# A change to a kernel

A Trainium2 kernel in raw Bass. Each change is traced through the code before it is run; then its result is given, and at the end why.

## The inputs

From the reference program:

~~~python
D_MODEL = 1024
BATCH = 1
SEQ = 1024
DEPTH = 1
DEC_BATCH = 8
DEC_SEQ = 16
PAST_LEN = 512
CHUNK = 64
N_MEM = 256
FOX_HEAD_DIM = 64
FOX_HEADS = D_MODEL // 128
FOX_WIDTH = FOX_HEADS * FOX_HEAD_DIM
POOL_WINDOWS = (2, 4, 8, 16)
POOL_GROUPS = 4
POOL_WIDTH = D_MODEL // 2
POOL_GROUP_DIM = POOL_WIDTH // POOL_GROUPS
POOL_HIST = 15
MEM_HEADS = 4
MEM_WIDTH = D_MODEL // 2
MEM_HEAD_DIM = MEM_WIDTH // MEM_HEADS
N_BRANCH = 3
D_FF = 4 * D_MODEL
Q_BLOCK = 128
EPS = 1e-6
FORGET_BIAS = 2.0
SPLIT_SIZES = (FOX_WIDTH, FOX_WIDTH, FOX_WIDTH, FOX_HEADS, POOL_WIDTH, MEM_WIDTH, N_BRANCH * D_MODEL)
IN_DIM = 3 * FOX_WIDTH + FOX_HEADS + POOL_WIDTH + MEM_WIDTH + N_BRANCH * D_MODEL
kernel_name = 'fox_pool_memory_hybrid_stream_step'
_drawn_inputs = setup_inputs
def setup_inputs(seed: int = 0) -> dict:
    key = jax.random.key(seed)
    ks = jax.random.split(key, 24)
    def nrm(k, shape, scale=1.0):
        return scale * jax.random.normal(k, shape, jnp.float32)
    D = D_MODEL
    return {
        'x_prompt': nrm(ks[0], (BATCH, SEQ, D)),
        'x_sample': nrm(ks[1], (DEC_BATCH, DEC_SEQ, D)),
        'mem_prompt': nrm(ks[2], (BATCH, N_MEM, D)),
        'cache_fox_k': nrm(ks[3], (DEPTH, DEC_BATCH, PAST_LEN, FOX_HEADS, FOX_HEAD_DIM)),
        'cache_fox_v': nrm(ks[4], (DEPTH, DEC_BATCH, PAST_LEN, FOX_HEADS, FOX_HEAD_DIM)),
        'cache_fox_logf': jax.nn.log_sigmoid(FORGET_BIAS + nrm(ks[5], (DEPTH, DEC_BATCH, PAST_LEN, FOX_HEADS), 0.5)),
        'cache_pool': nrm(ks[6], (DEPTH, DEC_BATCH, POOL_HIST, POOL_WIDTH)),
        'cache_mem_k': nrm(ks[7], (DEPTH, DEC_BATCH, N_MEM, MEM_HEADS, MEM_HEAD_DIM)),
        'cache_mem_v': nrm(ks[8], (DEPTH, DEC_BATCH, N_MEM, MEM_HEADS, MEM_HEAD_DIM)),
        'g_attn': 1.0 + nrm(ks[9], (DEPTH, D), 0.1),
        'w_in': nrm(ks[10], (DEPTH, D, IN_DIM), D ** -0.5),
        'b_f': FORGET_BIAS + nrm(ks[11], (DEPTH, FOX_HEADS), 0.1),
        'w_pool': nrm(ks[12], (DEPTH, POOL_GROUPS, POOL_GROUP_DIM, POOL_GROUP_DIM), POOL_GROUP_DIM ** -0.5),
        's_pool': 1.0 + nrm(ks[13], (DEPTH, POOL_WIDTH), 0.1),
        'g_mem': 1.0 + nrm(ks[14], (DEPTH, D), 0.1),
        'w_mkv': nrm(ks[15], (DEPTH, D, 2 * MEM_WIDTH), D ** -0.5),
        'w_br_fox': nrm(ks[16], (DEPTH, FOX_WIDTH, D), FOX_WIDTH ** -0.5),
        'w_br_pool': nrm(ks[17], (DEPTH, POOL_WIDTH, D), POOL_WIDTH ** -0.5),
        'w_br_mem': nrm(ks[18], (DEPTH, MEM_WIDTH, D), MEM_WIDTH ** -0.5),
        'w_out': nrm(ks[19], (DEPTH, D, D), D ** -0.5),
        'g_mlp': 1.0 + nrm(ks[20], (DEPTH, D), 0.1),
        'w_up': nrm(ks[21], (DEPTH, D, D_FF), D ** -0.5),
        'w_down': nrm(ks[22], (DEPTH, D_FF, D), D_FF ** -0.5),
        'g_final': 1.0 + nrm(ks[23], (D,), 0.1),
    }
def setup_inputs(seed=0):
    import zlib
    import numpy as np
    out = dict(_drawn_inputs(seed))
    spreads = {}
    factors = {}
    for name, (base, spread) in spreads.items():
        noise = np.random.default_rng([zlib.crc32(name.encode()), seed]).standard_normal(out[name].shape)
        drawn = base * np.exp(spread * noise) if base else spread * noise
        out[name] = __import__('jax').numpy.asarray(drawn.astype(out[name].dtype))
    for name, factor in factors.items():
        out[name] = (out[name] * factor).astype(out[name].dtype)
    return out
~~~

## The kernel

This version passes the check below. Parts that the changes do not touch are left out, as marked.

~~~python
from contextlib import ExitStack
from dataclasses import dataclass
import concourse.bass as bass
from concourse import mybir
ALU = mybir.AluOpType
ACT = mybir.ActivationFunctionType
F32 = mybir.dt.float32
F32R = mybir.dt.float32r
AX_X = mybir.AxisListType.X
P = 128
BIG = 2.0 ** 127
EPS = 1e-6
# ... lines 13 to 23 left out
def encoder_program(nc, x_prompt, x_sample, mem_prompt, cache_fox_k, cache_fox_v, cache_fox_logf, cache_pool,
# ... lines 25 to 29 left out
    SEQ = x_prompt.shape[1]
    NB, NQ = x_sample.shape[0], x_sample.shape[1]
    PAST = cache_fox_k.shape[2]
    FH, FD = cache_fox_k.shape[3], cache_fox_k.shape[4]
# ... lines 34 to 39 left out
    KT = D // P
    BT = FW // P
    QT = SEQ // P
# ... lines 43 to 79 left out
    def add(kind, i, j=0, src=None, kt=KT, blocks=3, halves=None, hi=0, c=-1):
        last = plan[-1] if plan else None
# ... lines 82 to 94 left out
    for g, ns in enumerate(((0, 1, 2), (3, 4, 5), (6, 7))):
        for n in ns:
            add("memkv", n, src=wmkv[:, :, (n % 2) * MH * MD + (n // 2) * P:(n % 2) * MH * MD + (n // 2 + 1) * P],
                blocks=1, halves=1)
# ... lines 99 to 177 left out
    with ExitStack() as ctx:
        def sem(name):
            return ctx.enter_context(nc.semaphore(name))
        ps = ctx.enter_context(nc.psum_tensor("ps", [P, 8, 512], F32))
# ... lines 182 to 184 left out
        def tensor(name, shape, at, dt=F32):
            size = 4
            for n in shape[1:]:
                size *= n
            assert at % 32 == 0 and at + size <= SIZE, (name, at, size)
            return nc.alloc_sbuf_tensor_at(name, shape, dt, offset=BASE + at)
# ... lines 191 to 195 left out
        A_AT, X_AT, W_AT = 0, 8 * KT * T, 8 * KT * T + 8 * BT * T
        C_AT = W_AT + 6 * 4 * KT * P
        A = parts("act", [P, KT, T], A_AT)
        X = parts("branch", [P, BT, T], X_AT)
        x_raw = tensor("branch_raw", [P, BT, T], X_AT + 4 * BT * T)
        w_raw = [tensor(f"w_raw{k}", [P, KT, P], W_AT + 4096 * k) for k in range(2)]
# ... lines 202 to 208 stand in the diff
        s_col = tensor("s_col", [P, BT], C_AT + 1696)
        g_col = tensor("g_col", [P, KT], C_AT + 1728)
        cnt_col = tensor("cnt_col", [P, 16], C_AT + 1760)
        small = tensor("small", [P, 20], C_AT + 1824)
        MX, NM, SUM, RC = [[small[:, 4 * i + k:4 * i + k + 1] for k in range(4)] for i in range(4)]
        PAD = small[:, 16:17]
        ident_2 = tensor("ident_2", [P, FD], C_AT + 1920, F32R)
        R_AT = C_AT + 2176
# ... lines 217 to 223 left out
        ME = [tensor(f"memn_{x}", [P, KT, NMEM], X_AT + 4 * T * (2 + BT * n), F32R) for n, x in enumerate(("hi", "lo"))]
# ... lines 225 to 233 left out
        f_cm = tensor("f_cm", [P, P], R2_AT + 28576)
# ... lines 235 to 244 left out
        fp = [tensor(f"fox_p{k}", [P, SEQ], R_AT + (4096 * k if k < 2 else 77312)) for k in range(3)]
        fpt = parts("fox_pt", [P, QT, 2 * P], R_AT + 8192)
        negc = tensor("fox_negc", [P, 2, SEQ], R_AT + 24576)
        fo = tensor("fox_o", [P, SEQ], R_AT + 32768)
# ... lines 249 to 251 left out
        fk = tensor("fox_k", [P, 2, SEQ], R2_AT + 16384, F32R)
        fv = tensor("fox_v", [P, QT, 4, FD], R2_AT + 24576, F32R)
        vf = tensor("fox_vf", [P, T], R2_AT + 32768)
        fot = tensor("fox_ot", [P, 2 * P], R3_AT + 13824)
# ... lines 256 to 258 left out
        QS = parts("qs", [P, BT, P], R3_AT + 5120)
        KS = parts("ks", [P, BT, P], R3_AT + 9216)
# ... lines 261 to 306 left out
        consts_made, consts_step, consts_in = sem("consts_made"), sem("consts_step"), sem("consts_in")
# ... lines 308 to 315 left out
        xn = group("xn", "squared", "rooted", "recip", "scaled", "turned", "hi", "done")
        fs = group("forget", "log", "turned", "tok", "cache_in", "new_in",
                   "cache_turned", "ext", "c", "cs", "c_stored", "stored", "b_in", "zero", "masks", "mask_sum")
        po = group("pool", "hist_in", "w_in", "w_hi", "w_lo", "hist_t", "clear", "hist", "u", "tail_t", "tail", "step",
                   "first", "pooled", "d_hi", "d_lo", "stored", "mix", "mix_hi", "mix_lo")
        LOG = {n: i + 1 for i, n in enumerate(("neg", "exp", "plus", "ln", "logf", "neg_logf"))}
        tok_full = sem("tok_full")
# ... lines 323 to 329 stand in the diff
        mg = group("merge", "added", "hi", "lo")
        prod_stored = [sem(f"prod_stored{k}") for k in range(2)]
        prev_in = [sem(f"prev_in{k}") for k in range(3)]
        me = group("mem", "in", "hi", "lo", "q_in0", "q_in1", "q_hi", "q_lo")
        xr = group("refill", "in", "hi", "lo")
        ou = group("out", "xtok_in0", "xtok_in1", "turned", "x", "hg_hi", "hg_lo", "sq", "acc", "summed",
                   "rooted", "rstd")
        ff = group("ffn", "a", "hi", "lo")
        fin = group("fin", "turned", "y")
        y_stored = [sem(f"y_stored{k}") for k in range(3)]
        lw = group("w_last", "in", "hi", "lo")
# ... lines 341 to 346 left out
        def cols(j):
            return slice(j * TB, (j + 1) * TB)
# ... lines 349 to 383 left out
        def split_lo(dve, c):
            if c >= len(weights):
                return
            kt = weights[c][1]
            dve.wait_ge(w_hi[c % 2], c // 2 + 1)
            nc.vector.tensor_tensor(W[c % 2][1][:, 0:kt, :], w_raw[c % 2][:, 0:kt, :],
# ... lines 390 to 397 stand in the diff
            return u[:, 16 + SEQ:UW].rearrange("p (b t) -> p b t", b=NB)
        def mix_bank(n):
            return ps[:, (0, 1, 4)[n % 3], 0:TB]
        def norm_tile(t):
            if t < NT:
                return A, slice(t * P, (t + 1) * P), g_x, (xp_rows[:, t, :] if t < QT else xs_rows)
            return ME, slice((t - NT) * P, (t - NT + 1) * P), g_m, mem_rows[:, t - NT, :]
# ... lines 405 to 409 left out
        def last_piece(q):
            return slice(q * D // 4, (q + 1) * D // 4)
# ... lines 412 to 429 left out
        def _(sp):
# ... lines 431 to 459 left out
            def forget(what):
# ... lines 461 to 473 left out
                if what == "cs":
                    sp.wait_ge(fs["cs"], 1)
                    sp.dma_start(negc_s.rearrange("(r q) c -> r q c", q=NQ),
                                 f_cs[:].unsqueeze(1).broadcast_to([NB * FH, NQ, PAST + NQ])).then_inc(fs["c_stored"], 16)
            def load_negc(p):
                if p:
                    sp.wait_ge(at_s["s_read"], 16 * p)
# ... lines 481 to 484 left out
                sp.dma_start(negc[:].rearrange("p h s -> p (h s)"),
                             negc_p[p].partition_broadcast(P)).then_inc(at_s["negc_in"], 16)
# ... lines 487 to 496 left out
            def load_bias(i):
                if i:
                    sp.wait_ge(sa["s_read"], i)
                sp.dma_start(sf["bias"][:], negc_s[i * FH * NQ:(i + 1) * FH * NQ, :]).then_inc(sa["bias_in"], 16)
            def fox(p, s):
                if s == 17 and p == BT - 1:
                    sp.wait_ge(at_s["t_over"], UNITS)
                    load_keys(samples[0], 0)
                if s == 18:
                    sp.wait_ge(at_s["o_done"], 8 * (p + 1))
                    sp.dma_start(o_fox[:, p, :], fo[:]).then_inc(at_s["o_stored"], 16)
                    if p == BT - 1:
                        sp.wait_ge(at_s["pv_over"], PAIRS)
# ... lines 510 to 573 left out
            def load_xtok(n):
# ... lines 575 to 578 left out
                cs = slice(n * P, (n + 1) * P)
                sp.dma_start(xtok[n % 2][:, 0:QT, :], xp_rows[:, :, cs]).then_inc(ou[f"xtok_in{n % 2}"], 16)
                sp.dma_start(xtok[n % 2][:, QT, :], xs_rows[:, cs]).then_inc(ou[f"xtok_in{n % 2}"], 16)
            def load_prev(m, n, j):
                i = 3 * n + j
                if i == 0 and m == 1:
                    sp.wait_ge(sa["s_over"], NB)
# ... lines 586 to 589 left out
            for s in plan[FIRST:]:
                for x in range(s.halves):
# ... lines 592 to 614 left out
                    if s.kind in ("memturn", "kturn", "vturn") or s.kind == "qm" and x % 2:
# ... lines 616 to 619 left out
                        cs = slice(s.i * P, (s.i + 1) * P)
                        if s.kind == "memturn":
                            cs = slice(s.i // 2 * P, (s.i // 2 + 1) * P)
                            sp.dma_start((mv_out if s.i % 2 else mk_out)[:, :, cs], buf[:, 0:MT, :]).then_inc(stored, 16)
                        elif s.kind == "qm":
                            sp.dma_start(mem_q[:, s.i, cols(j)], buf[:].rearrange("p t c -> p (t c)")).then_inc(stored, 16)
                        else:
                            big, rest = (kp_out, ks_out) if s.kind == "kturn" else (vp_out, vs_out)
                            tiles = min(3, QT - 3 * j)
                            sp.dma_start(big[:, 3 * j:3 * j + tiles, cs], buf[:, 0:tiles, :]).then_inc(stored, 16)
                            if j == 2:
                                sp.dma_start(rest[:, cs], buf[:, 2, :]).then_inc(stored, 16)
# ... lines 632 to 650 left out
            for t in range(NT):
                sp.wait_ge(fin["y"], t + 1)
                dst = yp_rows[:, t, :] if t < QT else y_sample.rearrange("b q d -> (b q) d")
                sp.dma_start(dst, y_t[t % 3][:]).then_inc(y_stored[t % 3], 16)
# ... lines 655 to 661 left out
        def _(pool):
# ... lines 663 to 669 left out
            nc.gpsimd.affine_select(out=ident[:], in_=ident[:], compare_op=ALU.not_equal, fill=1.0, base=0,
                                    pattern=[[-1, P]], channel_multiplier=1).then_inc(consts_made, 1)
# ... lines 672 to 675 left out
            then_next(nc.gpsimd.memset(f_cm[:], 0.0))
            nc.gpsimd.affine_select(out=f_cm[:], in_=f_cm[:], compare_op=ALU.is_ge, fill=-BIG, base=0,
# ... lines 678 to 684 left out
            def head_blocks(a):
                mine = a.b["block"]
                then_next(nc.gpsimd.memset(mine[:], 1.0))
                view = mine[:].rearrange("p (h d) -> p h d", h=a.heads)
                then_next(nc.gpsimd.affine_select(out=view, in_=view, compare_op=ALU.is_ge, fill=0.0, base=0,
                                                  pattern=[[-NQ, a.heads], [0, 512 // a.heads]],
                                                  channel_multiplier=1))
# ... lines 692 to 698 stand in the diff
            pool.wait_ge(at_s["o_stored"], 16 * BT)
            for i in range(NB):
                if i:
                    pool.wait_ge(sa["s_over"], i)
                for x in range(2):
# ... lines 704 to 710 left out
        def _(pe):
# ... lines 712 to 726 left out
            pe.wait_ge(consts_made, 1)
# ... lines 728 to 762 left out
            def mix(n):
                g, j = divmod(n, 3)
# ... lines 765 to 771 left out
                for i, (a, z) in enumerate(COMBOS):
                    last = nc.tensor.matmul(mix_bank(n), wp[a][:, g, :], X[z][:, g, cols(j)], start=(i == 0), stop=(i == 2))
                last.then_inc(po["mix"], 1)
            def fox(p, s):
                n = 16 * p
# ... lines 777 to 783 stand in the diff
                    for lo in range(0, keys, 512):
# ... lines 785 to 801 stand in the diff
                            last = nc.tensor.matmul(ps[:, 4, lo:2 * P], fv[:, x, 2 * h:2 * h + 2, :],
                                                    fpt[z][:, x, lo:2 * P], start=(x == 0 and z == 0),
                                                    stop=(x == blocks - 1 and z == 1))
                    last.then_inc(at_s["pv_over"], 1)
                def turn(u):
# ... lines 807 to 813 stand in the diff
                    scores(s)
                if s >= 4 and s % 2 == 0:
                    if s == 4:
                        emptied(pe, at["vturn", p, 0].b + 2)
                    values(s - 3)
                if 2 <= s <= 17:
                    turn(s - 2)
            def turn_keys(a, i, part):
                c = a.base + i
                if part == 0:
                    pe.wait_ge(sa["k_in"], 16 * (c + 1))
                    if i == 0 and a.new:
                        pe.wait_ge(at_s["s_read"], UNITS)
                    elif i == 0:
                        pe.wait_ge(at_s["exp"], UNITS + M_UNITS)
# ... lines 829 to 835 left out
            def sample(k, s):
                a, (i, part) = samples[k], divmod(s, 3)
                c, b = a.base + i, a.b
                def scores():
# ... lines 840 to 844 left out
                    if i and a.new:
                        pe.wait_ge(sa["s_read"], c)
# ... lines 847 to 849 left out
                    if i >= 2:
                        pe.wait_ge(sa["o_done"], c - 1)
                    elif i:
                        pass
                    elif a.new:
                        pe.wait_ge(at_s["pt_lo"], UNITS)
                    else:
                        pe.wait_ge(at_s["pt_lo"], UNITS + M_UNITS)
# ... lines 858 to 865 left out
                    last.then_inc(sa["s_over"], 1)
                def values():
# ... lines 868 to 877 left out
                    last.then_inc(sa["pv_over"], 1)
                def turned_out():
                    pe.wait_ge(sa["om"], c)
                    if i < NB:
                        pe.wait_ge(sa["s_read" if a.new else "exp"], c + 1)
# ... lines 883 to 886 left out
                def turn():
                    pe.wait_ge(sa["p_ready"], c + 1)
                    if i:
                        pe.wait_ge(sa["om"], c)
                    elif a.new:
                        pe.wait_ge(at_s["o_done"], PAIRS)
                    else:
                        pe.wait_ge(at_s["o_done"], PAIRS + M_PAIRS)
# ... lines 895 to 914 left out
            def mem(s):
                def scores(u):
# ... lines 917 to 919 left out
                    if u == 0:
                        pe.wait_ge(me["lo"], 3)
                    if u >= 2:
                        pe.wait_ge(at_s["exp"], UNITS + u - 1)
# ... lines 924 to 926 left out
                    last.then_inc(at_s["s_over"], 1)
                def values(u):
                    h, j = u // QT, u // 2
                    pe.wait_ge(at_s["pt_lo"], UNITS + u + 1)
                    if j:
                        pe.wait_ge(at_s["o_done"], PAIRS + j)
# ... lines 933 to 939 left out
                    last.then_inc(at_s["pv_over"], 1)
                def turn(u):
                    pe.wait_ge(at_s["p_ready"], UNITS + u + 1)
# ... lines 943 to 1023 left out
            def turned(s, x):
                b = s.b + x
                emptied(pe, b - 3)
                dst = bank(b)
# ... lines 1028 to 1048 left out
            for s in plan[FIRST:]:
                for x in range(s.halves):
# ... lines 1051 to 1057 left out
                    elif s.kind == "br":
                        if s.j == 0 and s.i == 0:
                            pe.wait_ge(po["mix_lo"], 3 * BT)
                        elif s.j == 0:
                            pe.wait_ge(xr["lo"], BT if s.i == 1 else 2 * BT + 1)
                            if s.i == 1:
                                pe.wait_ge(sa["o_done"], NB)
                        product(s, x, X, kt=BT)
                    elif s.kind == "out":
                        if s.i == 0:
                            pe.wait_ge(mg["lo"], 3 * (KT - 1) + j + 1)
# ... lines 1069 to 1075 left out
                    elif s.kind == "down":
                        if s.j == 0:
                            pe.wait_ge(ff["lo"], 3 * CH * s.i + 3 * (CH - 1) + j + 1)
# ... lines 1079 to 1084 left out
        def _(act):
            def stats(t):
                act.wait_ge(xi[t % 4], 16 * (t // 4 + 1))
                nc.scalar.activation(x_sq[:], x_in[t % 4][:], ACT.Square, accum_out=col(SUM, t)).then_inc(xn["squared"], 1)
# ... lines 1089 to 1091 left out
            def turned_hi(t):
                act.wait_ge(xn["turned"], t + 1)
                dst, tokens, _, _ = norm_tile(t)
                nc.scalar.activation(dst[0][:, :, tokens], norm_banks(t), ACT.Copy).then_inc(xn["hi"], 1)
# ... lines 1096 to 1116 left out
            act.wait_ge(consts_made, 1)
            nc.scalar.activation(col(RC, 3), eps_t[:], ACT.Sqrt)
# ... lines 1119 to 1145 left out
            def mix(n):
                g, j = divmod(n, 3)
# ... lines 1148 to 1152 left out
            def exponent(u, src, dst, scale):
                if u < UNITS:
                    act.wait_ge(at_s["s_read"], u + 1)
                else:
                    act.wait_ge(at_s["negmax"], u - UNITS + 1)
                    if u - UNITS >= 3:
                        act.wait_ge(at_s["t_over"], u - 2)
                bias = col(MX if u < UNITS else NM, u)
                nc.scalar.activation(dst, src, ACT.Exp, bias=bias, scale=scale,
                                     accum_out=col(SUM, u)).then_inc(at_s["exp"], 1)
            def turned_parts(u, dst, blocks):
# ... lines 1164 to 1170 stand in the diff
                nc.scalar.activation(p, p, ACT.Copy, scale=col(RC, u)).then_inc(at_s["p_ready"], 1)
# ... lines 1172 to 1180 stand in the diff
                    h = (s - 3) // QT
                    r, other = slice(FD * h, FD * (h + 1)), slice(FD * (1 - h), FD * (2 - h))
# ... lines 1183 to 1189 stand in the diff
                act.wait_ge(sa["ot_over"], NB)
                act.wait_ge(sa["v_lo"], NB)
                act.wait_ge(me["in"], 48)
                nc.scalar.activation(mk[0][:], mk_raw[:], ACT.Copy).then_inc(me["hi"], 1)
                queries_hi(0)
                nc.scalar.activation(mv[0][:], mv_raw[:], ACT.Copy).then_inc(me["hi"], 1)
                nc.scalar.activation(MQS[0][:], mqs_raw[:], ACT.Copy).then_inc(me["hi"], 1)
            def queries_hi(h):
                act.wait_ge(me[f"q_in{h % 2}"], 16 * (h // 2 + 1))
                if h >= 2:
                    act.wait_ge(at_s["s_over"], UNITS + QT * (h - 1))
                nc.scalar.activation(mq[h % 2][0][:], mq_raw[h % 2][:], ACT.Copy).then_inc(me["q_hi"], 1)
            def mem(s):
                u = UNITS + s
                if 1 <= s <= M_UNITS:
                    normalise(u - 1, mp[(s - 1) % 3][:])
                if s < M_UNITS and s % 2 == 0:
                    exponent(u, ps[:, s % 2, 0:NMEM], mp[s % 3][:], M_SCALE)
                if 2 <= s <= M_UNITS + 1:
                    turned_parts(u - 2, mpt, MT)
# ... lines 1210 to 1213 left out
            def keys_hi(a, i, part):
                c = a.base + i
                if i == 0 and part == 0:
                    act.wait_ge(at_s["pv_over"], PAIRS if a.new else PAIRS + M_PAIRS)
                elif part == 0:
                    act.wait_ge(sa["s_over"], c)
# ... lines 1220 to 1223 left out
            def sample(k, s):
                a, (i, part) = samples[k], divmod(s, 3)
                c, b = a.base + i, a.b
                p = b["p"][:, 0:a.width()]
                def out():
# ... lines 1229 to 1233 left out
                    else:
                        nc.scalar.activation(b["os"][:, :, (i - 1) * NQ:i * NQ], src, ACT.Copy).then_inc(sa["o_done"], 1)
                if part == 0 and i < NB:
                    if a.new:
                        act.wait_ge(sa["s_read"], c + 1)
                        nc.scalar.activation(p, p, ACT.Exp, bias=col(MX, c), scale=-1.0,
                                             accum_out=col(SUM, c)).then_inc(sa["exp"], 1)
                    else:
# ... lines 1242 to 1244 left out
                        nc.scalar.activation(p, ps[:, 2, 0:a.tiles * P], ACT.Exp, bias=col(NM, c), scale=M_SCALE,
                                             accum_out=col(SUM, c)).then_inc(sa["exp"], 1)
                    act.wait_ge(sa["recip"], c + 1)
                    nc.scalar.activation(p, p, ACT.Copy, scale=col(RC, c)).then_inc(sa["p_ready"], 1)
                elif part == 0:
                    out()
                elif part == 1:
# ... lines 1252 to 1262 left out
                    if i:
                        act.wait_ge(sa["pv_over"], c)
# ... lines 1265 to 1271 left out
            def refill(k, g):
                if g == 0:
                    act.wait_ge(xr["in"], 16 * BT * (k + 1))
                nc.scalar.activation(X[0][:, g, 0:SEQ], x_raw[:, g, 0:SEQ], ACT.Copy).then_inc(xr["hi"], 1)
                if k and g == BT - 1:
                    act.wait_ge(sa["o_done"], 2 * NB)
                    nc.scalar.activation(X[0][:, :, SEQ:T], sm["os"][:], ACT.Copy).then_inc(xr["hi"], 1)
# ... lines 1279 to 1283 left out
            def last_hi(q):
                act.wait_ge(lw["in"], 16)
                nc.scalar.activation(LW[0][:, :, last_piece(q)], last_raw[:, :, last_piece(q)], ACT.Copy).then_inc(lw["hi"], 1)
            def fin_stats(t):
                act.wait_ge(fin["turned"], t + 1)
                nc.scalar.activation(y_sq[:], fin_banks(t).rearrange("p b c -> p (b c)"), ACT.Square,
                                     accum_out=col(SUM, t)).then_inc(xn["squared"], 1)
# ... lines 1291 to 1318 left out
            def leave(s, j):
# ... lines 1320 to 1339 left out
                if s.kind == "br":
                    if s.i == 2:
                        i = 3 * s.j + j
                        act.wait_ge(mg["added"], 3 * KT + i + 1)
                        nc.scalar.activation(M[0][:, s.j, cols(j)], prod1[i % 2][:], ACT.Copy, scale=0.5).then_inc(mg["hi"], 1)
# ... lines 1345 to 1363 left out
                elif s.kind == "qm":
                    n = tok_use(s.kind, s.i, j)
                    tok_free(act, s.kind, s.i, j, n)
                    if s.i == 0 and j == 0:
                        act.wait_ge(at_s["t_over"], UNITS)
# ... lines 1369 to 1377 left out
                elif s.kind in ("q", "k"):
                    dst, rest, scale = (fq, QS, FD ** -0.5) if s.kind == "q" else (fk, KS, 1.0)
# ... lines 1380 to 1397 left out
                elif s.kind == "gate":
# ... lines 1399 to 1401 left out
                    if s.i == 2 and s.j == 1:
                        act.wait_ge(sa["pt_lo"], 2 * NB)
                        act.wait_ge(sa["s_over"], 2 * NB)
# ... lines 1405 to 1434 left out
        def _(dve):
            dve.wait_ge(consts_made, 1)
            nc.vector.tensor_copy(ident_r[:], ident[:])
            nc.vector.tensor_tensor(ident_2[:], ident[:, 0:FD], ident[:, FD:P], ALU.add)
            def scaled(t):
                dve.wait_ge(xn["rooted"], t + 1)
                nc.vector.reciprocal(col(NM, t), col(RC, t)).then_inc(xn["recip"], 1)
                dve.wait_ge(xn["recip"], t + 1)
# ... lines 1443 to 1448 left out
                nc.vector.scalar_tensor_tensor(out=xs[t % 3][:], in0=x_in[t % 4][:], scalar=col(NM, t),
                                               in1=norm_tile(t)[2][:], op0=ALU.mult,
                                               op1=ALU.mult).then_inc(xn["scaled"], 1)
            def turned_lo(t):
                dst, tokens, _, _ = norm_tile(t)
                dve.wait_ge(xn["hi"], t + 1)
                nc.vector.tensor_tensor(dst[1][:, :, tokens], norm_banks(t), dst[0][:, :, tokens].bitcast(F32),
# ... lines 1456 to 1465 left out
                    split_lo(dve, 1)
            for k in range(1, 3):
                last = nc.vector.memset(u_t[k][:], 0.0)
            last.then_inc(po["clear"], 1)
# ... lines 1470 to 1476 stand in the diff
            dve.wait_ge(fs["mask_sum"], 1)
            nc.vector.tensor_scalar(mask_new[:], mask_new[:], -1.0, BIG, ALU.add, ALU.mult)
            def forget(what):
                if what == "neg":
                    emptied(dve, plan[4].b)
                    nc.vector.scalar_tensor_tensor(out=f_e[:], in0=f_x[:], scalar=-1.0, in1=f_x[:], op0=ALU.mult,
                                                   op1=ALU.min).then_inc(fs["log"], 1)
                if what == "plus":
                    dve.wait_ge(fs["log"], LOG["exp"])
                    nc.vector.tensor_scalar(f_e[:], f_e[:], 1.0, None, ALU.add).then_inc(fs["log"], 1)
                if what == "logf":
# ... lines 1488 to 1491 left out
                    nc.vector.tensor_scalar(f_nl[:], f_x[:], -1.0, None, ALU.mult).then_inc(fs["log"], 1)
                if what == "scan":
                    dve.wait_ge(fs["log"], LOG["neg_logf"])
                    dve.wait_ge(fs["zero"], 1)
                    nc.vector.tensor_tensor_scan(f_c[:], f_nl[:, 0:SEQ], f_zero[0:FH, :], 0.0, ALU.add,
                                                 ALU.add).then_inc(fs["c"], 1)
                if what == "tok":
# ... lines 1499 to 1501 left out
                    nc.vector.tensor_scalar(f_ext[:, 0:PAST], ps[0:NB * FH, 1, 0:PAST], -1.0, None,
                                            ALU.mult).then_inc(fs["ext"], 1)
                if what == "cs":
                    dve.wait_ge(fs["ext"], 1)
                    dve.wait_ge(fs["new_in"], 16 * NB)
                    nc.vector.tensor_tensor_scan(f_cs[:], f_ext[:], f_zero[:, 0:PAST + NQ], 0.0, ALU.add,
                                                 ALU.add).then_inc(fs["cs"], 1)
            steps = [0]
            def pool_means(g):
# ... lines 1511 to 1522 left out
                for x in range(g + 1):
                    dst, d = u_t[1 + x % 2], 2 ** x
                    nc.vector.tensor_tensor(dst[:, d:UW], src[:, d:UW], src[:, 0:UW - d], ALU.add).then_inc(po["step"], 1)
                    steps[0] += 1
                    dve.wait_ge(po["step"], steps[0])
                    src = dst
# ... lines 1529 to 1531 left out
                nc.vector.tensor_tensor(pooled[:, 0:w], src[:, 16:16 + w], cnt_col[:, 0:w], ALU.mult).then_inc(po["first"], 1)
                nc.vector.scalar_tensor_tensor(out=pooled[:, w:SEQ], in0=src[:, 16 + w:16 + SEQ], scalar=1.0 / w,
                                               in1=raw[:, 16 + w:16 + SEQ], op0=ALU.mult, op1=ALU.subtract)
                nc.vector.scalar_tensor_tensor(out=pooled[:, SEQ:T].rearrange("p (b q) -> p b q", b=NB),
                                               in0=pooled_view(src)[:, :, 16:16 + NQ], scalar=1.0 / w,
                                               in1=seg[:, :, 16:16 + NQ], op0=ALU.mult, op1=ALU.subtract)
# ... lines 1538 to 1546 left out
            def mix(n):
                g, j = divmod(n, 3)
                dve.wait_ge(po["mix_hi"], n + 1)
                nc.vector.scalar_tensor_tensor(out=X[1][:, g, cols(j)], in0=mix_bank(n), scalar=s_col[:, g:g + 1],
                                               in1=X[0][:, g, cols(j)].bitcast(F32), op0=ALU.mult,
                                               op1=ALU.subtract).then_inc(po["mix_lo"], 1)
            def reciprocal(u):
# ... lines 1554 to 1571 stand in the diff
                    nc.vector.memset(PAD, 0.0)
                    nc.vector.tensor_tensor_reduce(out=fp[u % 3][:, 0:n],
                                                   in0=ps[:, 0:2, :].rearrange("p a c -> p (a c)")[:, 0:n],
# ... lines 1575 to 1589 stand in the diff
                    dve.wait_ge(me["hi"], n + 1)
                    nc.vector.tensor_tensor(dst[1][:], src[:], dst[0][:].bitcast(F32), ALU.subtract).then_inc(me["lo"], 1)
                    if n == 0:
                        queries_lo(0)
            def queries_lo(h):
# ... lines 1595 to 1597 left out
            def mem(s):
                u = UNITS + s
                if 1 <= s <= M_UNITS:
                    reciprocal(u - 1)
                if s < M_UNITS:
                    dve.wait_ge(at_s["s_over"], u + 1)
                    nc.vector.tensor_reduce(col(MX, u), ps[:, s % 2, 0:NMEM], AX_X, ALU.max).then_inc(sa["max"], 1)
                    dve.wait_ge(sa["max"], s + 1)
                    nc.vector.tensor_scalar(col(NM, u), col(MX, u), -M_SCALE, None, ALU.mult).then_inc(at_s["negmax"], 1)
                if 2 <= s <= M_UNITS + 1:
                    turned_parts(u - 2, mpt, MT)
                if s >= 4 and s % 2 == 0:
                    h, i = divmod(s - 3, QT)
                    j = (s - 3) // 2
                    dve.wait_ge(at_s["pv_over"], PAIRS + j + 1)
                    if h >= 2 and i == 1:
                        dve.wait_ge(at_s["o_stored"], 16 * (BT + h - 1))
                    nc.vector.tensor_copy(mo[h % 2][:, (i - 1) * P:(i + 1) * P],
                                          ps[:, 4, 0:2 * P]).then_inc(at_s["o_done"], 1)
# ... lines 1617 to 1625 left out
            def queries(a, i):
                c, per = a.base + i, a.heads // 4
                if i:
                    dve.wait_ge(sa["s_over"], c)
                for x in range(2):
                    w = P + NQ * per
                    for h in range(per):
                        r = slice(P // per * h, P // per * (h + 1))
                        dst = a.b["qpad"][x][r, :].rearrange("p (j w) -> p j w", w=w)[:, :, h * NQ:(h + 1) * NQ]
                        last = nc.vector.tensor_copy(dst, a.q[x][r, :, i * NQ:(i + 1) * NQ].bitcast(F32))
                last.then_inc(sa["q_pad"], 1)
            def first(k, part):
                a = samples[k]
                if part == 0:
                    dve.wait_ge(at_s["pv_over"], PAIRS + M_PAIRS * k)
# ... lines 1641 to 1653 left out
            def sample(k, s):
                a, (i, part) = samples[k], divmod(s, 3)
                c, b = a.base + i, a.b
                def masked_out():
                    if i == 1:
                        dve.wait_ge(sa["block"], k + 1)
                    dve.wait_ge(sa["pv_over"], c)
                    if c >= 2:
                        dve.wait_ge(sa["ot_over"], c - 1)
                    nc.vector.tensor_tensor(b["om"][:], ps[:, 4, :], b["block"][:], ALU.mult).then_inc(sa["om"], 1)
                def out():
                    if a.new:
                        dve.wait_ge(sa["o_hi"], c)
                        cs = slice(SEQ + (i - 1) * NQ, SEQ + i * NQ)
                        nc.vector.tensor_tensor(X[1][:, :, cs], ps[:, 2, 0:4 * NQ].rearrange("p (j q) -> p j q", q=NQ),
                                                X[0][:, :, cs].bitcast(F32), ALU.subtract).then_inc(sa["o_done"], 1)
                if part == 0 and i < NB and a.new:
                    dve.wait_ge(sa["bias_in"], 16 * (c + 1))
                    new = b["bias"][:, a.tiles * P:a.width()]
                    nc.vector.tensor_tensor(new, new, mask_new[:], ALU.add).then_inc(sa["masked"], 1)
                    dve.wait_ge(sa["masked"], c + 1)
                    dve.wait_ge(sa["s_over"], c + 1)
# ... lines 1676 to 1679 left out
                    nc.vector.tensor_tensor_reduce(out=b["p"][:].rearrange(two, a=2), in0=ps[:, 2:4, 0:a.width() // 2],
                                                   in1=b["bias"][:].rearrange(two, a=2), scale=-1.0, scalar=3.0e38,
                                                   op0=ALU.add, op1=ALU.min,
                                                   accum_out=col(MX, c)).then_inc(sa["s_read"], 1)
                elif part == 0 and i < NB:
                    dve.wait_ge(sa["s_over"], c + 1)
                    nc.vector.tensor_reduce(col(MX, c), ps[:, 2, 0:a.tiles * P], AX_X, ALU.max).then_inc(sa["max"], 1)
                    dve.wait_ge(sa["max"], M_UNITS + i + 1)
                    nc.vector.tensor_scalar(col(NM, c), col(MX, c), -M_SCALE, None, ALU.mult).then_inc(sa["negmax"], 1)
                if part == 0 and i < NB:
                    dve.wait_ge(sa["exp"], c + 1)
                    nc.vector.reciprocal(col(RC, c), col(SUM, c)).then_inc(sa["recip"], 1)
# ... lines 1692 to 1771 left out
            def leave(s, j):
# ... lines 1773 to 1775 left out
                if s.kind in ("q", "k"):
                    dst, rest, scale = (fq, QS, FD ** -0.5) if s.kind == "q" else (fk, KS, 1.0)
# ... lines 1778 to 1807 left out
                elif s.kind == "br":
# ... lines 1809 to 1816 left out
                    gate, dst = (gate1, prod1[i % 2]) if s.i else (gate0, prod0[i % 2])
# ... lines 1818 to 1894 left out
~~~

## The check

Each version is built for the chip and then run in the instruction-level simulator with its race detector on. The run must end, and the outputs must be finite and agree with the reference within bounds. A version can fail by a data race, a semaphore race, a deadlock, NaN or inf, wrong values, a read of memory that it has not written, or a refusal by the build. The simulator fills memory that was never written with NaN and refuses most reads of bytes that still belong to an earlier tile. The race detector takes semaphore waits and drains, with what follows from them, as order. Queue order serves between TensorE's matmuls and transposes, except in the row-tile case below; on another engine it does not order a compute instruction's write after an earlier compute instruction's read, whatever the distance. It also counts as data races, when nothing orders them, two engines on one PSUM bank and 32-partition quadrant, reads included; two matmuls from different row tiles of one tiling mode into one bank and quadrant; and two Pool instructions in which different Q7 cores both read or both write the same 16 partitions, the cores being counted from each operand's start partition. A wait on an engine's compute instruction covers its earlier compute instructions. Most reads of SBUF or PSUM bytes last written under another tensor's name are refused, padding included.

## Change 1, to the kernel above

~~~diff
--- before.py
+++ after.py
@@ -202,7 +202,7 @@
         W = [parts(f"w{k}", [P, KT, P], W_AT + 8192 + 8192 * k) for k in range(2)]
         ident = tensor("ident", [P, P], C_AT)
         ident_r = tensor("ident_r", [P, P], C_AT + 512, F32R)
-        causal_r = tensor("causal_r", [P, P], C_AT + 1024, F32R)
+        causal = tensor("causal", [P, P], C_AT + 1024)
         rsel = tensor("rsel", [P, NQ], C_AT + 1536)
         mask_new = tensor("mask_new", [P, NQ], C_AT + 1600)
         eps_t = tensor("eps_t", [P, 1], C_AT + 1664)
@@ -323,7 +323,7 @@
         tok_stored = [sem(f"tok_stored{k}") for k in range(NTOK)]
         kst_stored = sem("kst_stored")
         at_s = group("at", "s_over", "s_read", "negmax", "exp", "recip", "p_ready", "t_over", "pt_hi", "pt_lo",
-                     "pv_over", "o_low", "o_done", "negc_in", "o_stored")
+                     "pv_over", "o_low", "o_done", "negc_in", "future", "o_stored")
         sa = group("sample", "k_in", "v_in", "vn_in", "bias_in", "q_clear", "q_pad", "kt_over", "kt_hi", "kt_lo",
                    "s_over", "masked", "s_read", "negmax", "exp", "recip", "p_ready", "pt_over", "pt_hi", "pt_lo",
                    "v_hi", "v_lo", "pv_over", "om", "ot_over", "o_hi", "o_done", "block", "max", "k_new")
@@ -390,8 +390,13 @@
                                     W[c % 2][0][:, 0:kt, :].bitcast(F32), ALU.subtract).then_inc(w_lo[c % 2], 1)
         UNITS, PAIRS = 16 * BT, 8 * BT
         M_UNITS, M_PAIRS = MH * QT, MH * QT // 2
+        def first_query(u):
+            return (QT - 1 - u % QT) * P
         def col(group_of, u):
             return group_of[u % 4]
+        def place(u):
+            c = 1 - u % 2 if u < UNITS else u % 2
+            return slice(c * P, (c + 1) * P)
         def turned_tiles():
             return ps[:, 2:4, :].rearrange("p a (x q) -> p (a x) q", q=P)
         def pooled_view(u):
@@ -692,7 +697,22 @@
                 nc.gpsimd.affine_select(out=view, in_=view, compare_op=ALU.is_ge, fill=0.0, base=NQ - 1,
                                         pattern=[[NQ, a.heads], [0, 512 // a.heads]],
                                         channel_multiplier=-1).then_inc(sa["block"], 1)
-            pool.wait_ge(at_s["s_over"], UNITS)
+            pool.wait_ge(consts_made, 2)
+            def mask(u):
+                if u % (2 * QT) == 0:
+                    pool.wait_ge(at_s["negc_in"], 16 * (u // (2 * QT) + 1))
+                if u % QT:
+                    pool.wait_ge(at_s["s_read"], u)
+                keys = negc[:, u // QT % 2, first_query(u):first_query(u) + P]
+                nc.gpsimd.tensor_tensor(keys, keys, causal[:], ALU.add).then_inc(at_s["future"], 1)
+            for u in range(UNITS):
+                if u % (2 * QT) == 0:
+                    mask(u)
+                if (u + 1) % (2 * QT):
+                    mask(u + 1)
+                pool.wait_ge(at_s["recip"], u + 1)
+                p = fp[u % 3][:, 0:first_query(u) + P]
+                nc.gpsimd.tensor_scalar(p, p, col(RC, u), None, ALU.mult).then_inc(at_s["p_ready"], 1)
             for k in range(2):
                 pool.wait_ge(prod_stored[k], 16 * 3 * KT // 2)
             head_blocks(samples[0])
@@ -777,7 +797,7 @@
                 def scores(u):
                     if n + u == 0:
                         pe.wait_ge(po["mix_lo"], 3 * BT)
-                    h, i = divmod(u, QT)
+                    h, i = u // QT, QT - 1 - u % QT
                     if n + u:
                         pe.wait_ge(at_s["s_read"], n + u)
                     keys = (i + 1) * P
@@ -785,17 +805,14 @@
                         hi = min(lo + 512, keys)
                         for a in range(2):
                             last = nc.tensor.matmul(ps[:, lo // 512, 0:hi - lo], fq[a][:, h, i * P:(i + 1) * P],
-                                                    fk[:, h, lo:hi], start=(a == 0), stop=(a == 1 and hi < keys))
-                        if hi == keys:
-                            last = nc.tensor.matmul(ps[:, lo // 512, hi - lo - P:hi - lo], ident_r[:], causal_r[:],
-                                                    start=False, stop=True)
+                                                    fk[:, h, lo:hi], start=(a == 0), stop=(a == 1))
                     last.then_inc(at_s["s_over"], 1)
                 def values(u):
                     h, j = u // QT, (n + u) // 2
                     pe.wait_ge(at_s["pt_lo"], n + u + 1)
                     if j:
                         pe.wait_ge(at_s["o_done"], j)
-                    blocks = u % QT + 1
+                    blocks = QT - (u - 1) % QT
                     for x in range(blocks):
                         lo = P if x == blocks - 1 else 0
                         for z in range(2):
@@ -807,7 +824,7 @@
                     pe.wait_ge(at_s["p_ready"], n + u + 1)
                     if n + u:
                         pe.wait_ge(at_s["pt_lo"], n + u)
-                    for x in range(u % QT + 1):
+                    for x in range(QT - u % QT):
                         last = nc.tensor.transpose(turned_tiles()[:, x, :], fp[(n + u) % 3][:, x * P:(x + 1) * P], ident[:])
                     last.then_inc(at_s["t_over"], 1)
                 if s < 16:
@@ -1164,7 +1181,7 @@
                 act.wait_ge(at_s["t_over"], u + 1)
                 if u % 2 == 0 and u:
                     act.wait_ge(at_s["pv_over"], u // 2)
-                nc.scalar.activation(dst[0][:, 0:blocks, u % 2 * P:(u % 2 + 1) * P], turned_tiles()[:, 0:blocks, :],
+                nc.scalar.activation(dst[0][:, 0:blocks, place(u)], turned_tiles()[:, 0:blocks, :],
                                      ACT.Copy).then_inc(at_s["pt_hi"], 1)
             def normalise(u, p):
                 act.wait_ge(at_s["recip"], u + 1)
@@ -1172,9 +1189,7 @@
             def fox(p, s):
                 u = 16 * p + s
                 def p_of(x):
-                    return fp[x % 3][:, 0:(x % QT + 1) * P]
-                if 1 <= s <= 16:
-                    normalise(u - 1, p_of(u - 1))
+                    return fp[x % 3][:, 0:first_query(x) + P]
                 if s < 16 and s % 2 == 0:
                     exponent(u, p_of(u), p_of(u), -1.0)
                 if s >= 4 and s % 2 == 0:
@@ -1183,7 +1198,7 @@
                     act.wait_ge(at_s["pv_over"], (u - 3) // 2 + 1)
                     nc.scalar.activation(fot[r, :], ps[other, 4, 0:2 * P], ACT.Copy).then_inc(at_s["o_low"], 1)
                 if 2 <= s <= 17:
-                    turned_parts(u - 2, fpt, (u - 2) % QT + 1)
+                    turned_parts(u - 2, fpt, QT - (u - 2) % QT)
                 if s < 16 and s % 2:
                     exponent(u, p_of(u), p_of(u), -1.0)
             def mem_parts():
@@ -1470,7 +1485,7 @@
             split_lo(dve, 2)
             nc.vector.memset(f_zero[:], 0.0).then_inc(fs["zero"], 1)
             dve.wait_ge(fs["masks"], 1)
-            nc.vector.tensor_copy(causal_r[:], f_cm[:])
+            nc.vector.tensor_copy(causal[:], f_cm[:]).then_inc(consts_made, 1)
             nc.vector.tensor_reduce(rsel[:], f_m3[:].rearrange("p h q -> p q h"), AX_X, ALU.add)
             nc.vector.tensor_reduce(mask_new[:], f_m4[:].rearrange("p h q -> p q h"), AX_X,
                                     ALU.add).then_inc(fs["mask_sum"], 1)
@@ -1554,18 +1569,19 @@
                 dve.wait_ge(at_s["exp"], u + 1)
                 nc.vector.reciprocal(col(RC, u), col(SUM, u)).then_inc(at_s["recip"], 1)
             def turned_parts(u, dst, blocks):
-                cs = slice(u % 2 * P, (u % 2 + 1) * P)
+                cs = place(u)
                 dve.wait_ge(at_s["pt_hi"], u + 1)
                 nc.vector.tensor_tensor(dst[1][:, 0:blocks, cs], turned_tiles()[:, 0:blocks, :],
                                         dst[0][:, 0:blocks, cs].bitcast(F32), ALU.subtract).then_inc(at_s["pt_lo"], 1)
             def fox(p, s):
-                u, i = 16 * p + s, s % QT
-                n = (i + 1) * P
+                u = 16 * p + s
+                n = first_query(u) + P
                 if 1 <= s <= 16:
                     reciprocal(u - 1)
                 if s < 16:
                     if s == 0:
                         dve.wait_ge(at_s["negc_in"], 16 * (p + 1))
+                    dve.wait_ge(at_s["future"], u + 1)
                     dve.wait_ge(at_s["s_over"], u + 1)
                     if u >= 3:
                         dve.wait_ge(at_s["t_over"], u - 2)
@@ -1575,15 +1591,15 @@
                                                    in1=negc[:, s // QT, 0:n], scale=-1.0, scalar=3.0e38, op0=ALU.add,
                                                    op1=ALU.min, accum_out=col(MX, u)).then_inc(at_s["s_read"], 1)
                 if 2 <= s <= 17:
-                    turned_parts(u - 2, fpt, (u - 2) % QT + 1)
+                    turned_parts(u - 2, fpt, QT - (u - 2) % QT)
                 if s >= 4 and s % 2 == 0:
-                    h, i = divmod(s - 3, QT)
+                    h, i = (s - 3) // QT, QT - 1 - (s - 3) % QT
                     j = (u - 3) // 2
                     dve.wait_ge(at_s["o_low"], j + 1)
                     if s == 4 and p:
                         dve.wait_ge(at_s["o_stored"], 16 * p)
                     r = slice(FD * h, FD * (h + 1))
-                    nc.vector.tensor_tensor(fo[r, (i - 1) * P:(i + 1) * P], ps[r, 4, 0:2 * P], fot[r, :],
+                    nc.vector.tensor_tensor(fo[r, i * P:(i + 2) * P], ps[r, 4, 0:2 * P], fot[r, :],
                                             ALU.add).then_inc(at_s["o_done"], 1)
             def mem_parts():
                 for n, (dst, src) in enumerate(((mk, mk_raw), (mv, mv_raw), (MQS, mqs_raw))):
~~~

### Trace

1. The hunks in order.
- `causal_r` (F32R) becomes `causal` (F32), same 512 bytes at C_AT+1024.
- `at_s` gains `future`.
- `first_query(u)` = (7 - u%8)*128 with QT = 8. `place(u)` gives column half 1-u%2 for fox units and u%2 for mem units.
- Pool: the `s_over` wait goes; a wait `consts_made` 2, `mask(u)` on `negc`, and an in-place scale of `fp` with `p_ready` come in.
- PE: query block order reversed, causal matmul into banks 0-1 dropped, counts of `values` and `turn` reversed.
- ACT: `place(u)`, fox `normalise` removed, reversed widths.
- DVE: `causal` copied from `f_cm` with a `consts_made` increment; widths, `future` wait and `fo` columns changed.

2. Operands of the new Pool work. `nc.gpsimd.tensor_tensor(keys, keys, causal[:], ALU.add)` takes 128 x 128 fp32 from SBUF and returns it in place. `tensor_scalar(p, p, col(RC, u), None, ALU.mult)` takes SBUF plus a [P,1] column. Neither touches PSUM, which the Trainium skill forbids to GPSIMD. Every operand starts at partition 0, so core k stays on its own 16 partitions. That skill also warns that consecutive Pool instructions are no barrier between cores; here no instruction reads another core's partitions.

3. Who writes `causal`? `nc.vector.tensor_copy(causal[:], f_cm[:]).then_inc(consts_made, 1)`, and `pool.wait_ge(consts_made, 2)` precedes the loop. Can the second increment satisfy a wait for 1 early? DVE opens with `dve.wait_ge(consts_made, 1)`, so its increment follows Pool's; a value of at least 1 always includes the Pool one. The waits for 1 keep their meaning. Value 2 needs exactly one earlier increment; the printed lines show only the one on `ident`, and some setup lines are left out.

4. Mask values. The old product ident.T @ causal added causal[query, key] to the scores. The new one adds causal[partition, key] to `negc`, whose partitions carry queries after `partition_broadcast(P)`. DVE forms -(score + negc) with accumulated minimum, so a masked entry is about +2^127, below 3.0e38. ACT's exp of minus that plus `MX` is 0. Signs and finiteness hold.

5. Does a changed diagonal spoil later units? Unit 0 masks keys 896:1024 and reads 0:1024. Unit 1 masks 768:896 and reads 0:896, so it does not see unit 0's block. Unit 7 masks 0:128 and reads 0:128. Unit 8 takes head 1 at 896:1024. Every block is masked once per load. This is why the order is reversed, and it closes.

6. Is `negc` written while DVE reads it? `mask(1)` writes 768:896, inside unit 0's read, but waits `s_read` 1. `mask(7)` waits `s_read` 7. `mask(8)` has no `s_read` wait but writes the other head. `mask(16)` waits `negc_in` 32. The next DMA waits `s_read` 16; DVE's unit 15 had waited `future` 16, so all masks precede the reload.

7. `future` counts. Pool at u=0 runs masks 0 and 1; at u=1 mask 2; at u=14 mask 15; at u=15 none; at u=16 masks 16 and 17. Values go up in unit order, and DVE unit u waits u+1. For u=63 the last mask is issued at u=62, value 64.

8. Is there a cycle? At u=5 Pool waits `s_read` 6 for mask 6, supplied by DVE step 5. That step needs `future` 6, from Pool's u=4, and `t_over` 3, unit 2's turn at PE step 4, whose `p_ready` 3 came at Pool's u=2. Pool then waits `recip` 6, first in DVE step 6, before that step's `future` 7 wait; it needs `exp` 6, which needs only `s_read` 6 besides earlier ACT work. That work at step 5 is unit 3's turned parts: `p_ready` 4 came at Pool's u=3. At u=15 Pool waits `recip` 16, supplied at s=16 before the next pair. No cycle appears.

9. Slots. Could DVE rewrite `RC` under Pool? Reciprocal 4 uses slot 0 in step 5; step 4 waited `t_over` 2, which follows `p_ready` 2, hence Pool's read for unit 0. `fp[0]` is rewritten by unit 3 after `t_over` 1, after Pool's scale and PE's transposes. `SUM` slot 0 is rewritten by exp 4 after `s_read` 5, which lies after reciprocal 0 on DVE. ACT's exp precedes Pool's scale through `recip`.

10. `p_ready` changes producer from Pool to ACT at unit 64. ACT's last fox step waits `t_over` 64, and PE needed `p_ready` 64 for that. ACT's increments are ordered after Pool's last one. The final mem `RC` reuse is covered by the same chain through `pt_hi`.

11. Turned halves. Unit 0 (block 7) writes tiles 0:8, columns 128:256; unit 1 (block 6) tiles 0:7, columns 0:128. `values(1)` has blocks 8: x=0..6 read both halves, x=7 starts at lo=128. Nothing unwritten is read. `values(9)` repeats with 8 blocks and `values(15)` uses 2. At s=4 DVE writes `fo[6P:8P]`; at s=10 0:2P; at s=18 0:2P of head 1. Block order matches the halves. For mem units `place` equals the old slice.

12. PSUM. `stop=(a == 1)` closes each group of two matmuls, one bank each. Unit 0 now fills banks 0 and 1 at once; mix used banks 0, 1 and 4, and `pe.wait_ge(po["mix_lo"], 3 * BT)` covers all of them. Banks 2 and 3 are written by unit 0's eight transposes; their earlier users lie in lines left out.

13. The reversed order needs all keys and query block 7 at s=0, where 128 keys used to do, and all eight V tiles at s=4. `emptied(pe, at["vturn", p, 0].b + 2)` names the third V half, the last one. For `fq` and `fk`, `fox` prints no separate wait; order comes from the plan and `emptied`, which are left out. Likewise `fp` and `fpt` reach full size earlier, over space whose former owners are partly unseen. No printed line contradicts readiness, but this is not proved.

14. The removed Pool wait `s_over` 64 guarded `head_blocks`. Pool now passes `recip` 64, which implies `exp` 64, `s_read` 64 and `s_over` 64, a stronger point. The `prod_stored` waits stay.

15. No fault follows from printed lines. The riskiest new access is the in-place mask over `negc`, closed by `pool.wait_ge(at_s["s_read"], u)` and DVE's `future` wait. The remaining doubt is the earlier need for the last columns of `fq` and `fk`, which would show as a data race. The forecast is a pass.

Verdict before the run: it passes the check (chance of passing: 73 in 100).

### Result

The version passed the check. It also gave the right result on a Trainium2 chip.

## Why change 1 passed

A near version deadlocked:

~~~text
DeadlockException: Deadlock detected!
simulate(): machine quiescent with 20 timeline(s) still parked — deadlock:
  core 0 I-1269: parked on SemWait { wait: SyncWait { sync_type: semaphore, id: 181, ant_name: Some("at_negc_in"), wait_mode: sem_ge_imm, wait_value: Some(32), wait_reg: None }, receive_overhead_ns: 35 }
  core 0 I-15259: parked on SemWait { wait: SyncWait { sync_type: semaphore, id: 175, ant_name: Some("at_t_over"), wait_mode: sem_ge_imm, wait_value: Some(16), wait_reg: None }, receive_overhead_ns: 8 }
[cut]
~~~

From that version to this one:

~~~diff
--- before.py
+++ after.py
@@ -699,17 +699,19 @@
                                         channel_multiplier=-1).then_inc(sa["block"], 1)
             pool.wait_ge(consts_made, 2)
-            for u in range(UNITS + 1):
-                if u < UNITS:
-                    if u % (2 * QT) == 0:
-                        pool.wait_ge(at_s["negc_in"], 16 * (u // (2 * QT) + 1))
-                    if u % QT:
-                        pool.wait_ge(at_s["s_read"], u)
-                    keys = negc[:, u // QT % 2, first_query(u):first_query(u) + P]
-                    nc.gpsimd.tensor_tensor(keys, keys, causal[:], ALU.add).then_inc(at_s["future"], 1)
-                if u:
-                    pool.wait_ge(at_s["recip"], u)
-                    p = fp[(u - 1) % 3][:, 0:first_query(u - 1) + P]
-                    nc.gpsimd.tensor_scalar(p, p, col(RC, u - 1), None, ALU.mult).then_inc(at_s["p_ready"], 1)
-            pool.wait_ge(at_s["s_over"], UNITS)
+            def mask(u):
+                if u % (2 * QT) == 0:
+                    pool.wait_ge(at_s["negc_in"], 16 * (u // (2 * QT) + 1))
+                if u % QT:
+                    pool.wait_ge(at_s["s_read"], u)
+                keys = negc[:, u // QT % 2, first_query(u):first_query(u) + P]
+                nc.gpsimd.tensor_tensor(keys, keys, causal[:], ALU.add).then_inc(at_s["future"], 1)
+            for u in range(UNITS):
+                if u % (2 * QT) == 0:
+                    mask(u)
+                if (u + 1) % (2 * QT):
+                    mask(u + 1)
+                pool.wait_ge(at_s["recip"], u + 1)
+                p = fp[u % 3][:, 0:first_query(u) + P]
+                nc.gpsimd.tensor_scalar(p, p, col(RC, u), None, ALU.mult).then_inc(at_s["p_ready"], 1)
             for k in range(2):
                 pool.wait_ge(prod_stored[k], 16 * 3 * KT // 2)
~~~

It could most easily have broken at the pair boundary, where Pool both masks a freshly loaded `negc` and scales the previous pair's last unit. The line that keeps it right is `if (u + 1) % (2 * QT):`. At u=15 it skips `mask(16)`, so Pool waits only for `recip` 16, scales unit 15 and raises `p_ready` to 16. The wait for `negc_in` 32 comes afterwards, at u=16.

In the near version the trip u=16 waited for `negc_in` 32 before scaling unit 15. The message shows that wait parked, and a wait for `at_t_over` 16, the value `turned_parts` on ACT needs for unit 15. PE's turn of unit 15 waits for `p_ready` 16, which Pool had not given.

The closing link is likely on SP. The load for pair 1 likely stands there behind an earlier wait that needs unit 15 scaled. The place where `load_negc` is called is left out and the message is cut. `load_negc`'s own printed wait, `s_read` 16, does not need unit 15 scaled.

The rule comes from the code: an in-order queue must not wait on a result that needs its own later instruction. Simulator and chip both passed this version.

The trace in hindsight. The forecast was right. Steps 7 and 8 decided it: "at u=15 none" and "At u=15 Pool waits recip 16" are the exact order that prevents the near version's deadlock. They did not follow the reload through SP's earlier waits, so the riskiest wait, `negc_in` 32, was counted in step 6 but not tested for a cycle. Step 15 named the in-place mask as riskiest instead.

Step 10 is loose, since ACT's wait for `t_over` 64 stands at s=17, one step before its last fox step. Step 3 on earlier `consts_made` increments, step 12 on earlier users of banks 2 and 3, and step 13 on `fq`, `fk`, `fp` and `fpt` readiness rested on left-out lines; the passing run settles those doubts for the simulator's check, and the chip result was right.

To carry over. When per-unit work moves to an in-order queue that also waits for a periodic reload, check at the period boundary that the last unit's work is issued before the reload wait, following the loading queue's earlier waits too.
